# A change to a kernel

A Trainium2 kernel in Tile. Each change is traced through the code before it is run; then its result is given, and at the end why.

## The inputs

From the reference program:

~~~python
D_MODEL = 1024
BATCH = 1
SEQ = 512
DEPTH = 1
FOX_HEADS = 8
FOX_HEAD_DIM = 64
FOX_WIDTH = FOX_HEADS * FOX_HEAD_DIM
Q_BLOCK = 128
SSD_HEADS = 8
SSD_HEAD_DIM = 64
SSD_WIDTH = SSD_HEADS * SSD_HEAD_DIM
SSD_GROUPS = 2
SSD_STATE = 64
SSD_CONV = 4
SSD_CHUNK = 128
SSD_CONV_DIM = SSD_WIDTH + 2 * SSD_GROUPS * SSD_STATE
S5_GROUP = 16
S5_WIDTH = 512
S5_GROUPS = S5_WIDTH // S5_GROUP
S5_STATE = 64
D_FF = 2816
FFN_CONV = 3
N_BRANCH = 3
BRANCH_WIDTH = 512
ALPHA = (2 * DEPTH) ** 0.25
BETA = (8 * DEPTH) ** -0.25
LN_EPS = 1e-5
RMS_EPS = 1e-5
D_IN_PROJ = 3 * FOX_WIDTH + FOX_HEADS + SSD_WIDTH + SSD_CONV_DIM + SSD_HEADS + S5_WIDTH + N_BRANCH * D_MODEL
kernel_name = "fox_ssd_s5_gated_hybrid_deepnorm"
_first_inputs = setup_inputs
_narrow_inputs = setup_inputs
~~~

The reference program's inputs, by name, type and shape:

~~~text
x: float32 [1, 512, 1024]
w_in: float32 [1, 1024, 6416]
fox_f_bias: float32 [1, 8]
ssd_conv_w: float32 [1, 4, 768]
ssd_conv_b: float32 [1, 768]
ssd_dt_bias: float32 [1, 8]
ssd_a_log: float32 [1, 8]
ssd_d: float32 [1, 8]
ssd_norm_w: float32 [1, 512]
s5_a_re: float32 [1, 32, 64]
s5_a_im: float32 [1, 32, 64]
s5_b_re: float32 [1, 32, 64, 16]
s5_b_im: float32 [1, 32, 64, 16]
s5_c_re: float32 [1, 32, 16, 64]
s5_c_im: float32 [1, 32, 16, 64]
s5_log_step: float32 [1, 32]
s5_d: float32 [1, 512]
s5_w_glu: float32 [1, 512, 512]
s5_b_glu: float32 [1, 512]
w_branch: float32 [1, 3, 512, 1024]
b_gate: float32 [1, 3, 1024]
w_out: float32 [1, 1024, 1024]
ln1_g: float32 [1, 1024]
ln1_b: float32 [1, 1024]
ffn_w_up: float32 [1, 1024, 5632]
ffn_conv_w: float32 [1, 3, 5632]
ffn_conv_b: float32 [1, 5632]
ffn_w_down: float32 [1, 2816, 1024]
ln2_g: float32 [1, 1024]
ln2_b: float32 [1, 1024]
~~~

## The kernel

This version passes the check below. Parts that the changes do not touch are left out, as marked.

~~~python
from contextlib import ExitStack
import numpy as np
import concourse.bass as bass
import concourse.tile as tile
from concourse import mybir
from concourse._compat import with_exitstack
F32 = mybir.dt.float32
F32R = mybir.dt.float32r
I32 = mybir.dt.int32
AF = mybir.ActivationFunctionType
ALU = mybir.AluOpType
AX = mybir.AxisListType
P = 128
L = 512
D = 1024
KT = D // P
NB = L // P
H = 8
DFF = 2816
NF = DFF // P
ALPHA = 2.0 ** 0.25
EPS = 1e-5
BIG = 1e30
GELU_C = 0.7978845608028654
LOG1P = [2.0 / 1, 2.0 / 3, 2.0 / 5, 2.0 / 7, 2.0 / 9, 2.0 / 11, 2.0 / 13, 2.0 / 15]
TWO_PI_HI = 6.28125
TWO_PI_MID = 0.0019340515136718750
TWO_PI_LO = 1.2556659146e-06
INV_TWO_PI = 0.15915494309189535
MAGIC = 12582912.0
PI_SAFE = 3.1415925
EXP_LO, EXP_HI = -87.0, 88.0
LOG2E = 1.4426950408889634
LN2_HI, LN2_LO = 0.693359375, -2.12194440e-4
EXP_C = [1.0, 1.0, 1 / 2, 1 / 6, 1 / 24, 1 / 120, 1 / 720, 1 / 5040]
COLS = {}
_c = 0
for _n, _w in [("b_gate", 24), ("ssd_w", 24), ("ssd_b", 6), ("norm_w", 4), ("b_glu", 4),
               ("ln1_g", 8), ("ln1_b", 8), ("ffn_w", 132), ("ffn_b", 44),
               ("a_re", 32), ("a_im", 32), ("log_step", 32), ("sgn", 2), ("a_log", 8), ("ssd_d", 8)]:
    COLS[_n] = (_c, _c + _w)
    _c += _w
NCOLS = _c
NSLOT = 60
AHEAD = 3
ORDER = ("xbc0 xbc1 xbc2 xbc3 xbc4 z xbc5 v qk0 qk1 qk2 qk3".split() + ["g"] * 12 + ["glu0", "glu1"] + ["g"] * 12)
DNLAG = 2
class Stream:
    def __init__(self, tc, raw, ring, ahead, plan, slots, keep):
        self.tc, self.nc, self.raw, self.ring, self.ahead = tc, tc.nc, raw, ring, ahead
        self.slots, self.keep = slots, keep
        self.plan, self.out, self.made, self.used = plan, [], 0, 0
    def prefetch(self, n):
        nc = self.nc
        while self.made < min(n, len(self.plan)):
            key, src = self.plan[self.made]
            w = self.raw.tile([P, 1024], F32, name="wraw", tag="wraw")
            if self.made:
                nc.sync.dma_start(out=w, in_=src)
            else:
                hi = self.ring.tile([P, 1024], F32R, name="whi", tag="whi")
                lo = self.ring.tile([P, 1024], F32R, name="wlo", tag="wlo")
                for hf in range(2):
                    h_ = slice(hf * 512, (hf + 1) * 512)
                    nc.sync.dma_start(out=w[:, h_], in_=src[:, h_])
                    nc.scalar.activation(hi[:, h_], w[:, h_], AF.Copy)
                    nc.vector.tensor_tensor(out=lo[:, h_], in0=w[:, h_], in1=hi[:, h_].bitcast(F32), op=ALU.subtract)
                    if not hf:
                        self.between()
                r = (hi, lo)
            if key in self.keep:
                r = []
                for hf in range(2):
                    hi, lo = (self.slots.tile([P, 512], F32R, name="wk" + c_, tag="s2") for c_ in "hl")
                    ws = w[:, hf * 512:(hf + 1) * 512]
                    nc.scalar.activation(hi, ws, AF.Copy)
                    nc.vector.tensor_tensor(out=lo, in0=ws, in1=hi.bitcast(F32), op=ALU.subtract)
                    r.append((hi, lo))
            elif self.made:
                hi = self.ring.tile([P, 1024], F32R, name="whi", tag="whi")
                lo = self.ring.tile([P, 1024], F32R, name="wlo", tag="wlo")
                nc.scalar.activation(hi, w, AF.Copy)
                nc.vector.tensor_tensor(out=lo, in0=w, in1=hi.bitcast(F32), op=ALU.subtract)
                r = (hi, lo)
            self.out.append(r)
            self.made += 1
    def get(self, *key):
        assert self.plan[self.used][0] == key, (self.plan[self.used][0], key)
        self.prefetch(self.used + 1 + self.ahead)
        self.used += 1
        return self.out[self.used - 1]
@with_exitstack
def hybrid_trunk_kernel(ctx: ExitStack, tc: tile.TileContext, a, out):
    nc = tc.nc
    pe, dve, act, pool, sp = nc.tensor, nc.vector, nc.scalar, nc.gpsimd, nc.sync
    const = ctx.enter_context(tc.tile_pool(name="const", bufs=1))
    rawp = ctx.enter_context(tc.tile_pool(name="rawp", bufs=2))
    ringp = ctx.enter_context(tc.tile_pool(name="ringp", bufs=4))
    accp = ctx.enter_context(tc.tile_pool(name="accp", bufs=4, space=bass.MemoryType.PSUM))
    psp = ctx.enter_context(tc.tile_pool(name="psp", bufs=4, space=bass.MemoryType.PSUM))
    tiny = ctx.enter_context(tc.tile_pool(name="tiny", bufs=1))
    xpool = ctx.enter_context(tc.tile_pool(name="xpool", bufs=4))
    half = ctx.enter_context(tc.tile_pool(name="half", bufs=NSLOT))
    def acc(shape=(P, 512)):
        return accp.tile(list(shape), F32, name="acc", tag="acc")
    def ps(shape=(P, 512)):
        return psp.tile(list(shape), F32, name="ps", tag="ps")
    def s2(shape, dt=F32, name="s2"):
        return half.tile(list(shape), dt, name=name, tag="s2")
    def pair(name):
        return s2([P, L], F32R, name=name + "h"), s2([P, L], F32R, name=name + "l")
    def x_tiles(name):
        t = [tuple(xpool.tile([P, 4, L], F32R, name=name + c_, tag="x8") for c_ in "hl") for _ in range(2)]
        return t, [(t[k // 4][0][:, k % 4, :], t[k // 4][1][:, k % 4, :]) for k in range(KT)]
    def small(shape, name, dt=F32):
        return const.tile(list(shape), dt, name=name, tag=name)
    def tmp(shape, name, bufs=2):
        return tiny.tile(list(shape), F32, name=name, tag=name, bufs=bufs)
    def tt(o, x, y, op, eng=None):
        (eng or dve).tensor_tensor(out=o, in0=x, in1=y, op=op)
    def ts(o, x, s1, op0, s2_=None, op1=None, eng=None):
        if op1 is None:
            (eng or dve).tensor_scalar(out=o, in0=x, scalar1=s1, scalar2=None, op0=op0)
        else:
            (eng or dve).tensor_scalar(out=o, in0=x, scalar1=s1, scalar2=s2_, op0=op0, op1=op1)
    def stt(o, x, s, y, op0, op1):
        dve.scalar_tensor_tensor(out=o, in0=x, scalar=s, in1=y, op0=op0, op1=op1)
    def split(hi, lo, x, scale=None):
        if scale is None:
            act.activation(hi, x, AF.Copy)
            tt(lo, x, hi.bitcast(F32), ALU.subtract)
        else:
            act.activation(hi, x, AF.Copy, scale=scale)
            stt(lo, x, scale, hi.bitcast(F32), ALU.mult, ALU.subtract)
    def mm3(o, w, x, first, last):
        pe.matmul(o, w[0], x[0], start=first, stop=False)
        pe.matmul(o, w[0], x[1], start=False, stop=False)
        pe.matmul(o, w[1], x[0], start=False, stop=last)
    def col(n, i, j=None):
        c0 = COLS[n][0]
        return cols[:, c0 + i:c0 + (i + 1 if j is None else j)]
    def last1(x):
        return x.rearrange("p (a o) -> p a o", o=1)
    plan = [(("u", j), a["w_u"][j]) for j in range(4)]
    gates = [(r, j) for j in range(KT) for r in range(3)]
    def tiles_of(tok, gi):
        n_, j = tok.rstrip("0123456789"), int(tok.lstrip("abcdefghijklmnopqrstuvwxyz") or 0)
        if n_ in ("z", "v"):
            return [((n_, i), a["w_" + n_][i]) for i in range(4)]
        if n_ == "g":
            r, j = gates[gi]
            return [(("gate", r, j), a["w_gate"][8 * r + j])]
        return [((c_, j), a["w_" + c_][j]) for c_ in (n_ if n_ == "qk" else [n_])]
    gi = 0
    for tok in ORDER:
        plan += tiles_of(tok, gi)
        gi += tok == "g"
    assert gi == len(gates)
    plan += [(("br", r, i), a["w_branch"][r, i]) for i in range(4) for r in range(3)]
    plan += [(("out", k), a["w_out"][k]) for k in range(KT)]
    for j in range(NF):
        plan += [(("val", j), a["w_up"][j]), (("ffg", j), a["w_up"][NF + j])]
        if j % 2 and j >= 2 * DNLAG + 1:
            plan += [(("dn", 0, j // 2 - DNLAG), a["w_dn"][0, j // 2 - DNLAG])]
    plan += [(("dn", 0, i), a["w_dn"][0, i]) for i in range(NF // 2 - DNLAG, NF // 2)]
    NR = 4
    keep = {("out", k) for k in range(KT)}
    plan += [(("dn", 1, i), a["w_dn"][1, i]) for i in range(NF // 2 - NR)]
    W = Stream(tc, rawp, ringp, AHEAD, plan, half, keep)
    _, xp = x_tiles("xt")
    fdw = s2([P, KT, 16], name="fdw")
    fd = s2([P, KT, 32], F32R, name="fd")
    xraw = {}
    def load_x(k):
        xraw[k] = s2([P, L], name="xraw")
        sp.dma_start(out=xraw[k], in_=a["xT"][k])
    wz = s2([P, P], name="wz")
    dve.memset(wz, 0.0)
    wps = ps([P, P])
    for i in range(8):
        pe.matmul(wps, wz, wz, start=True, stop=True)
    with tc.high_priority():
        load_x(0)
        sp.dma_start(out=fdw, in_=a["w_fd"])
        split(xp[0][0], xp[0][1], xraw[0])
        split(fd[:, :, 0:16], fd[:, :, 16:32], fdw)
    def second_x():
        load_x(1)
        split(xp[1][0], xp[1][1], xraw[1])
    W.between = second_x
    W.prefetch(1)
    load_x(2)
    split(xp[2][0], xp[2][1], xraw[2])
    W.prefetch(2)
    load_x(3)
# ... lines 196 to 199 left out
    def gemm_T(wid, consume):
        wh, wl = W.get(*wid)
        o = acc()
        for k in range(KT):
            s = slice(k * P, (k + 1) * P)
            mm3(o, (wh[:, s], wl[:, s]), xp[k], k == 0, k == KT - 1)
            if k == 3:
                yield
        with tc.high_priority():
            consume(o)
        yield
    def gemm_N(nm, consume):
        o = [acc() for _ in range(NB)]
        for k in range(KT):
            if k % 2 == 0:
                wh, wl = W.get(nm, k // 2)
            s = slice((k % 2) * 512, (k % 2 + 1) * 512)
            for b in range(NB):
                t = slice(b * P, (b + 1) * P)
                xh, xl = xp[k][0][:, t], xp[k][1][:, t]
                pe.matmul(o[b], xh, wh[:, s], start=(k == 0), stop=False)
                pe.matmul(o[b], xh, wl[:, s], start=False, stop=False)
                pe.matmul(o[b], xl, wh[:, s], start=False, stop=(k == KT - 1))
            if k < KT - 1:
                yield
        with tc.high_priority():
            for b in range(NB):
                consume(b, o[b])
        yield
    def fill_first():
        fps = ps([32, L])
        o = [acc() for _ in range(4)]
        for i in range(4):
            W.ahead = 1 if i < 2 else AHEAD
            wh, wl = W.get("u", i)
            for kk in range(2):
                k = 2 * i + kk
                if k + 3 < KT:
                    split(xp[k + 3][0], xp[k + 3][1], xraw[k + 3])
                if k + 4 < KT:
                    load_x(k + 4)
                if k == 2:
                    sp.dma_start(out=fdc, in_=a["fd_cols"])
                    sp.dma_start(out=cols, in_=a["cols"])
                    sp.dma_start(out=ident, in_=a["ident"])
# ... lines 245 to 254 left out
        sp.dma_start(out=tri, in_=a["tri"])
# ... lines 256 to 262 left out
    V = {}
# ... lines 264 to 269 left out
    def fd_task():
        fd_y = V.pop("fd_y")
        y_ps = ps([P, 4, 16])
        for b in range(NB):
            pe.matmul(y_ps[:, b, :], fd_y[:, b * P:(b + 1) * P], fdc[:, 3:19], start=True, stop=True)
        S64 = [P, 64]
        yk = tmp(S64, "fdyk", 1)
        dve.tensor_copy(yk, y_ps.rearrange("p a b -> p (a b)"))
        e_, s_, s2_, p_ = (tmp(S64, "fd" + c_, 1) for c_ in "espq")
        stt(e_, yk, -1.0, yk, ALU.mult, ALU.max)
        act.activation(e_, e_, AF.Exp, scale=-1.0)
        wd = small([P, 16], "wd")
        dve.memset(wd[:, 0:8], -1.0)
        act.activation(wd[:, 8:16], col("a_log", 0, 8), AF.Exp)
        ts(wd[:, 8:16], wd[:, 8:16], -1.0, ALU.mult)
        yield 1
        ts(s_, e_, 2.0, ALU.add)
        dve.reciprocal(s_, s_)
        tt(s_, s_, e_, ALU.mult)
        tt(s2_, s_, s_, ALU.mult)
        ts(p_, s2_, LOG1P[7], ALU.mult)
        for c_ in (6, 5, 4, 3, 2, 1):
            stt(p_, p_, LOG1P[c_], s2_, ALU.add, ALU.mult)
        stt(p_, p_, LOG1P[0], s_, ALU.add, ALU.mult)
        stt(spl.rearrange("p a b -> p (a b)"), yk, 0.0, p_, ALU.max, ALU.add)
        ld = small([P, 4, 16], "ld")
        tt(ld, spl, wd.rearrange("p (o a) -> p o a", o=1).to_broadcast([P, 4, 16]), ALU.mult)
        yield 1
        ld_ps = ps([16, L])
        for b in range(NB):
            pe.transpose(ld_ps[:, b * P:(b + 1) * P], ld[:, b, :], ident)
        ones = small([16, P], "ones")
        dve.memset(ones, 1.0)
        cum = s2([16, L], name="cum")
        init = None
        for b in range(NB):
            s = slice(b * P, (b + 1) * P)
            if b:
                init = tmp([16, 1], "cini", 4)
                tt(init, cum[:, b * P - 1:b * P], fdc[0:16, 2:3], ALU.mult)
            dve.tensor_tensor_scan(out=cum[:, s], data0=ones, data1=ld_ps[:, s],
                                   initial=init if b else 0.0, op0=ALU.mult, op1=ALU.add)
        yield 1
        sp.dma_start(out=drc, in_=cum)
        ct_ps = ps([P, 4, 16])
        for b in range(NB):
            pe.transpose(ct_ps[:, b, :], cum[:, b * P:(b + 1) * P], ident[0:16, 0:16])
        dve.tensor_copy(cumt, ct_ps)
        ts(hbg, col("b_glu", 0, 4), 0.5, ALU.mult)
        ts(hb_gate, col("b_gate", 0, 24), 0.5, ALU.mult)
        V["cum"] = True
        yield 1
    G32 = [P, 32]
    SC = {}
    drg = tc.dram_tile([240, 4 * P], F32, name="drg")
    sg_neg, sg_pos = col("sgn", 0), col("sgn", 1)
    def exp_acc(o, x):
        k, r, p, keep = (tmp(G32, "ex" + c_, 1) for c_ in "krpm")
        ki = tiny.tile(G32, I32, name="exi", tag="exi", bufs=1)
# ... lines 329 to 342 left out
    def cmul(orr, oi, ar, ai, br, bi, shape, eng):
        t_ = s2([P, 4] + list(shape[1:]))
        t1, t2, t3, t4 = (t_[:, i] for i in range(4))
        tt(t1, ar, br, ALU.mult, eng)
        tt(t2, ai, bi, ALU.mult, eng)
        tt(t3, ar, bi, ALU.mult, eng)
        tt(t4, ai, br, ALU.mult, eng)
        tt(orr, t1, t2, ALU.subtract, eng)
        tt(oi, t3, t4, ALU.add, eng)
    raw = {}
    def s5_load():
        for n in ("b1", "b2", "c1", "c2"):
            raw[n] = s2([P, 32, 16], name="s5" + n)
            sp.dma_start(out=raw[n], in_=a["s5_" + n])
        SC["dsk"] = dsk = s2([P, 4, P], name="s5dsk")
        sp.dma_start(out=dsk[96:128], in_=a["s5_dskip"])
        zer = s2([112, 4 * P], name="zer")
        pool.memset(zer, 0.0)
        sp.dma_start(out=drg[128:240, :], in_=zer)
        yield 1
    def s5_const():
# ... lines 364 to 366 left out
        are, aim = col("a_re", 0, 32), col("a_im", 0, 32)
# ... lines 368 to 387 left out
        tt(q_["ai"], q_["mag"], q_["sn"], ALU.mult)
        ts(q_["nre"], q_["ar"], 1.0, ALU.subtract)
        tt(q_["den"], q_["lre"], q_["lre"], ALU.mult)
        tt(q_["x"], aim, aim, ALU.mult)
# ... lines 392 to 398 left out
        tt(q_["y"], q_["nre"], aim, ALU.mult)
        tt(q_["x"], q_["x"], q_["y"], ALU.subtract)
        tt(q_["ki"], q_["x"], q_["r2"], ALU.mult)
        yield 1
        def bc(x, n):
            return x.to_broadcast([P, 32, n])
# ... lines 405 to 415 left out
        tt(bb1, bb1, t1, ALU.add)
        tt(bb2, bb2, t2, ALU.subtract)
        Tr, Ti = s2([P, 32, 9], name="s5Tr"), s2([P, 32, 9], name="s5Ti")
        dve.memset(Tr[:, :, 8:9], 1.0)
# ... lines 420 to 431 left out
        def square():
            nonlocal ur, ui
            vr, vi = tmp(G32, "s5ur", 3), tmp(G32, "s5ui", 3)
            cmul(vr, vi, ur, ui, ur, ui, G32, pool)
            ur, ui = vr, vi
# ... lines 437 to 457 left out
    def s5_prep(qt):
        Tr, Ti, c1, c2, dsk = (SC[n] for n in ("Tr", "Ti", "c1", "c2", "dsk"))
        gr = slice(8 * qt, 8 * qt + 8)
        SH = [P, 4, 8, 16]
        def halves(name):
            return [s2(SH, name=name) for _ in range(2)]
        def outer(o, j0, x, y, eng):
            for v_ in range(2):
                g4 = slice(8 * qt + 4 * v_, 8 * qt + 4 * v_ + 4)
                def pw(t_):
                    return t_[:, g4, j0:j0 + 8].rearrange("p a (b o) -> p a b o", o=1).to_broadcast(SH)
                def ch(m):
                    return m[:, g4].rearrange("p a (o b) -> p a o b", o=1).to_broadcast(SH)
                u1 = s2(SH)
                tt(u1, pw(Ti), ch(y), ALU.mult, eng)
                tt(o[v_], pw(Tr), ch(x), ALU.mult, eng)
                yield 1
                tt(o[v_], o[v_], u1, ALU.add, eng)
                yield 1
        im_ = halves("s5I")
        yield from outer(im_, 1, SC["bb1"], SC["bb2"], dve)
        iv = [im_[g // 4][:, g % 4].rearrange("p s h -> p (s h)") for g in range(8)]
        yield 1
        g_ps = ps([P, 8, 16])
        for g in range(8):
            pe.matmul(g_ps[:, g, :], iv[g], c1[:, 8 * qt + g, :], start=True, stop=True)
        gsb = s2([P, 8, 16], name="s5g")
        act.copy(gsb, g_ps)
        it = []
        for v_ in range(2):
            tp = ps([P, 4, P])
            for j in range(4):
                pe.transpose(tp[:, j, :], iv[4 * v_ + j], ident)
            i_ = s2([P, 4, P], name="s5IT")
            act.copy(i_, tp)
            it += [i_[:, j] for j in range(4)]
        tt(gsb[96:128], gsb[96:128], dsk[96:128, qt].rearrange("p (a c) -> p a c", a=8), ALU.add)
        sp.dma_start(out=drg[0:128, P * qt:P * qt + P], in_=gsb.rearrange("p a c -> p (a c)"))
        (fr, fi), (hr, hi_) = SC["ph"]
        E8 = [P, 8, 8, 8]
        er, ei = s2([P, 8, 64], name="s5Er"), s2([P, 8, 64], name="s5Ei")
        ta, tb = s2(E8), s2(E8)
        def lo8(m):
            return m[:, gr].rearrange("p g (o b) -> p g o b", o=1).to_broadcast(E8)
        def hi8(m):
            return m[:, gr].rearrange("p g (a o) -> p g a o", o=1).to_broadcast(E8)
        er4, ei4 = (m.rearrange("p g (a b) -> p g a b", b=8) for m in (er, ei))
        tt(ta, hi8(hr), lo8(fr), ALU.mult, pool)
        tt(er4, hi8(hi_), lo8(fi), ALU.mult, pool)
        tt(er4, ta, er4, ALU.subtract, pool)
        tt(tb, hi8(hr), lo8(fi), ALU.mult, pool)
        tt(ei4, hi8(hi_), lo8(fr), ALU.mult, pool)
# ... lines 510 to 515 left out
        for v_ in range(2):
            mt = s2([P, 8, 64], name="s5Mt")
            sp.dma_start(out=mt, in_=bass.AP(drg.tensor, drg.offset + P * qt + 64 * v_,
                                             [[4 * P, P], [16 * 4 * P, 8], [1, 64]]))
            mts.append(mt)
# ... lines 521 to 528 left out
        ov = [om[g // 4][:, g % 4].rearrange("p t h -> p (t h)") for g in range(8)]
        s5m[qt] = (mm_, it, ov, er, ei, rho)
        yield 1
    def u_consume(qt, o):
        up = s2([P, 8, 64], name="up")
        act.copy(up.rearrange("p s c -> p c s"), o.rearrange("p (c s) -> p c s", s=8))
        dru = tc.dram_tile([P, 512], F32, name="dru%d" % qt)
        sp.dma_start(out=dru, in_=up.rearrange("p s c -> p (s c)"))
        s5u[qt] = dru
    def u_load(qt):
        uu = s2([P, 8, 64], name="s5U")
        src = s5u[qt].rearrange("(g h) (s c) -> s h g c", h=16, c=64)
        for s_ in range(8):
            sp.dma_start(out=uu[16 * s_:16 * s_ + 16], in_=src[s_])
        s5u[qt] = uu
    LOH, HIH = slice(0, 64), slice(64, 128)
    def s5_run(qt):
        while qt not in s5m:
            yield 1
        u_load(qt)
        yield 2
        mm_, it, om, er, ei, rho = s5m.pop(qt)
        uu = s5u.pop(qt)
        v = ps([P, 8, 64])
        for g in range(8):
            pe.matmul(v[:, g, :], it[g], uu[:, g, :], start=True, stop=True)
        vs = s2([P, 8, 64], name="s5V")
        act.copy(vs[LOH], v[HIH])
        act.copy(vs[HIH], v[LOH])
        w = s2([P, 8, 64], name="s5W")
        tt(w, v, er, ALU.mult)
        tt(vs, vs, ei, ALU.mult)
        tt(w, w, vs, ALU.add)
        sc = s2([P, 512], name="s5S")
        dve.tensor_tensor_scan(out=sc, data0=rho.rearrange("p a c -> p (a c)"), data1=w.rearrange("p a c -> p (a c)"),
                               initial=0.0, op0=ALU.mult, op1=ALU.add)
        yield 2
        sw = s2([P, 512], name="s5Sw")
        act.copy(sw[LOH], sc[HIH])
        act.copy(sw[HIH], sc[LOH])
        xx = s2([P, 8, 64], name="s5X")
        dve.memset(xx[:, :, 0:1], 0.0)
        sv, swv = (m.rearrange("p (a c) -> p a c", c=64) for m in (sc, sw))
        x1_, c63 = xx[:, :, 1:64], slice(0, 63)
        tt(x1_, sv[:, :, c63], er[:, :, c63], ALU.mult)
        tt(swv[:, :, c63], swv[:, :, c63], ei[:, :, c63], ALU.mult)
        tt(x1_, x1_, swv[:, :, c63], ALU.subtract)
        yield 4
        y = ps([P, 8, 64])
        for g in range(8):
            pe.matmul(y[:, g, :], mm_[g], uu[:, g, :], start=True, stop=False)
            pe.matmul(y[:, g, :], om[g], xx[:, g, :], start=False, stop=True)
        ysb = s2([P, 8, 64], name="s5Y")
        act.copy(ysb, y)
        yield 4
        dry = tc.dram_tile([P, 512], F32, name="dry%d" % qt)
        dst = dry.rearrange("(g h) (t c) -> t h g c", h=16, c=64)
        for t in range(8):
            sp.dma_start(out=dst[7 - t], in_=ysb[16 * t:16 * t + 16])
        yield 3
        yt = s2([P, 512], name="s5yt")
        sp.dma_start(out=yt, in_=dry)
        yield 3
        g1, g2 = s2([P, 512]), s2([P, 512], name="s5g2")
        tt(g1, yt, yt, ALU.mult, pool)
        ts(g1, g1, 0.044715, ALU.mult, 1.0, ALU.add, eng=pool)
        tt(g1, g1, yt, ALU.mult, pool)
        yield 3
        act.activation(g1, g1, AF.Tanh, scale=GELU_C)
        gy = pair("gy")
        stt(g2, g1, 1.0, yt, ALU.add, ALU.mult)
        split(gy[0], gy[1], g2)
        s5y[qt] = (g2, gy)
        yield 1
    ycT = []
    def glu_unit(i):
        wh, wl = W.get("glu", i)
        for jj in range(2):
# ... lines 607 to 617 left out
            hv, lv = (x_.rearrange("p (c s) -> p c s", s=8) for x_ in ycT[j])
            split(hv, lv, rv, 0.25)
            yield
    xbc, zt = {}, {}
    def xbc_consume(j):
        def f(o):
            c_ = s2([P, L], name="cv")
            act.activation(c_, o, AF.Identity, scale=hw[:, 4 * j + 3:4 * j + 4], bias=hw[:, 24 + j:25 + j])
            for d_ in (1, 2, 3):
                stt(c_[:, d_:], o[:, :L - d_], hw[:, 4 * j + 3 - d_:4 * j + 4 - d_], c_[:, d_:], ALU.mult, ALU.add)
            th = s2([P, L], name="cvt")
            act.activation(th, c_, AF.Tanh)
            r = s2([P, L], name="xbc")
            stt(r, th, 1.0, c_, ALU.add, ALU.mult)
            xbc[j] = r
        return f
    def z_consume(b, o):
        th = s2([P, L], name="zth")
        act.activation(th, o, AF.Tanh, scale=0.5)
        z_ = s2([P, L], name="z")
        stt(z_, th, 1.0, o, ALU.add, ALU.mult)
        zt[b] = z_
# ... lines 640 to 642 left out
    def b8(x, n=64):
        return last1(x).to_broadcast([P, 8, n])
    def ssd_chunk(c):
        t = slice(c * P, (c + 1) * P)
        arow = [s2([P, 4, P], name="arow") for _ in range(2)]
        for g in range(2):
            sp.dma_start(out=arow[g], in_=drc[8 + 4 * g:12 + 4 * g, t].rearrange("h (o l) -> o h l", o=1)
                         .broadcast_to([P, 4, P]))
        acs = cumt[:, c, 8:16]
        cbp = [ps([P, P]) for _ in range(2)]
        for g in range(2):
            r = slice(64 * g, 64 * g + 64)
            pe.matmul(cbp[g], xbc[4][r, t], xbc[5][r, t], start=True, stop=True)
        cbm = s2([P, 2, P], name="cbm")
        for g in range(2):
# ... lines 658 to 665 left out
        tt(xd, xv, b8(col("ssd_d", 0, 8)), ALU.mult)
        if c < NB - 1:
            bps = ps([P, P])
            pe.transpose(bps, xbc[4][:, t], ident)
            bsb = s2([P, P], name="bsb")
            act.copy(bsb, bps)
        yield 3
        df = []
        for g in range(2):
            d_ = s2([P, 4, P], name="df")
            for h in range(4):
                ts(d_[:, h, :], arow[g][:, h, :], acs[:, 4 * g + h:4 * g + h + 1], ALU.subtract, 0.0, ALU.min)
            act.activation(d_, d_, AF.Exp)
            df.append(d_)
            yield 1
        ea = tmp([P, 8], "ea")
        act.activation(ea, acs, AF.Exp)
        if c < NB - 1:
            de = tmp([P, 8], "de")
            for g in range(2):
                tt(de[:, 4 * g:4 * g + 4], arow[g][:, :, P - 1], acs[:, 4 * g:4 * g + 4], ALU.subtract)
            act.activation(de, de, AF.Exp)
            cd = tmp([P, 4], "cd")
            for g in range(2):
                r = slice(64 * g, 64 * g + 64)
                act.activation(cd[r], arow[g][r, :, P - 1], AF.Exp)
        yield 2
        for g in range(2):
            tt(df[g], df[g], cbm[:, g, :].rearrange("p (o l) -> p o l", o=1).to_broadcast([P, 4, P]), ALU.mult)
        if c < NB - 1:
            xde = s2(S8, name="xde")
            tt(xde, xdt, b8(de), ALU.mult, pool)
        yield 1
        yp = ps([P, 8, 64])
        for h in range(8):
            pe.matmul(yp[:, h, :], df[h // 4][:, h % 4, :], xdt[:, h, :], start=True, stop=True)
        ysum = s2(S8, name="ysum")
        tt(ysum, yp, xd, ALU.add)
        if c:
            yo = [ps([P, 4, 64]) for _ in range(2)]
            for g in range(2):
                r = slice(64 * g, 64 * g + 64)
                pe.matmul(yo[g].rearrange("p a b -> p (a b)"), xbc[5][r, t],
                          st["s"][r].rearrange("p a b -> p (a b)"), start=True, stop=True)
            yof = s2(S8, name="yof")
            for g in range(2):
                h4 = slice(4 * g, 4 * g + 4)
                tt(yof[:, h4], yo[g], last1(ea[:, h4]).to_broadcast([P, 4, 64]), ALU.mult)
            tt(ysum, ysum, yof, ALU.add)
        if c < NB - 1:
            sps = ps([P, 4, 64])
            for g in range(2):
                r = slice(64 * g, 64 * g + 64)
                pe.matmul(sps[r].rearrange("p a b -> p (a b)"), bsb[:, r],
                          xde[:, 4 * g:4 * g + 4, :].rearrange("p a b -> p (a b)"), start=True, stop=True)
            ns = s2([P, 4, 64], name="st")
            if c == 0:
                dve.tensor_copy(ns, sps)
            else:
                so = s2([P, 4, 64], name="so")
                tt(so, st["s"], last1(cd).to_broadcast([P, 4, 64]), ALU.mult, pool)
                tt(ns, so, sps, ALU.add)
            st["s"] = ns
        yz = s2(S8, name="yz")
        stt(yz.rearrange("p a b -> p (a b)"), ysum.rearrange("p a b -> p (a b)"), 0.5, zt[c], ALU.mult, ALU.mult)
        ss = tmp([P, 2], "ss")
        junk = s2([P, 256], name="junk")
        for g in range(2):
# ... lines 734 to 736 left out
        ts(ss, ss, 1.0 / 256, ALU.mult, EPS, ALU.add, eng=pool)
        rs = tmp([P, 2], "rs")
        tt(rs, ss, mhalf[:, 0:2], ALU.pow, pool)
        yn = s2(S8, name="yn")
# ... lines 741 to 744 left out
    ybT = []
    def yb_task():
        while len(yb_tok) < NB:
            yield 1
        for j in range(4):
            tp = ps([P, L])
            for b in range(NB):
                pe.transpose(tp[:, b * P:(b + 1) * P], yb_tok[b].rearrange("p a b -> p (a b)")[:, j * P:(j + 1) * P],
                             ident)
            r = s2([P, L], name="yT")
            act.activation(r, tp, AF.Copy, scale=col("norm_w", j))
            ybT.append(pair("yb"))
            split(ybT[j][0], ybT[j][1], r)
            if j % 2:
                yield 2
    qT, kT, vt = {}, {}, {}
    HD = (slice(0, 64), slice(64, 128))
    def q_consume(j):
        def f(o):
            for e, r in enumerate(HD):
                q_ = s2([P, L], F32R, name="qT")
                act.mul(q_[r], o[r], -0.125)
                stt(q_[HD[1 - e]], o[r], -0.125, q_[r].bitcast(F32), ALU.mult, ALU.subtract)
                qT[2 * j + e] = q_
        return f
    def k_consume(j):
        def f(o):
            kl = s2([P, L], F32R, name="kl")
            for e, r in enumerate(HD):
                k_ = s2([P, L], F32R, name="kT")
                act.copy(k_[r], o[r])
                act.copy(k_[HD[1 - e]], o[r])
                tt(kl[r], o[r], k_[r].bitcast(F32), ALU.subtract)
                kT[2 * j + e] = (k_, kl)
        return f
    def v_consume(b, o):
        vt[b] = s2([P, L], name="v")
        act.copy(vt[b], o)
    yaT = []
    fx = {}
    fox_units = [(h, i) for h in range(H) for i in range(NB)]
    def fox_rel(u):
        h, i = fox_units[u]
        n = (i + 1) * P
        rel = s2([P, n], name="rel")
        sp.dma_start(out=rel, in_=drc[h:h + 1, 0:n].broadcast_to([P, n]))
        ts(rel, rel, cumt[:, i, h:h + 1], ALU.subtract, eng=pool)
        pool.affine_select(out=rel[:, i * P:n], in_=rel[:, i * P:n], pattern=[[-1, P]], compare_op=ALU.is_ge,
                           fill=BIG, base=0, channel_multiplier=1)
        fx["rel", u] = rel
    def fox_score(u):
        h, i = fox_units[u]
        n = (i + 1) * P
        r = HD[h % 2]
        sps = ps([P, n])
        pe.matmul(sps, qT[h][:, i * P:n], kT[h][0][:, 0:n], start=True, stop=False)
        pe.matmul(sps, qT[h][r, i * P:n], kT[h][1][r, 0:n], start=False, stop=True)
        if i == 0:
            fx["sm", h] = tmp([P, 4], "sm", 3)
        sc = s2([P, n], name="sc")
        mn = tmp([P, 1], "mn", 4)
        dve.tensor_tensor_reduce(out=sc, in0=sps, in1=fx.pop(("rel", u)), scale=1.0, scalar=3e38,
                                 op0=ALU.add, op1=ALU.min, accum_out=mn)
        act.activation(sc, sc, AF.Exp, scale=-1.0, bias=mn, accum_out=fx["sm", h][:, i:i + 1])
        fx["sc", u] = sc
    def fox_tr(u):
        h, i = fox_units[u]
        n = (i + 1) * P
        sc = fx.pop(("sc", u))
        tp = ps([P, n])
        for b in range(i + 1):
            pe.transpose(tp[:, b * P:(b + 1) * P], sc[:, b * P:(b + 1) * P], ident)
        pt = s2([P, n], name="pt")
        act.copy(pt, tp)
        fx["pt", u] = pt
    def fox_pv(u):
        h, i = fox_units[u]
        if i == 0:
            fx["y", h] = ps([P, 4, 64])
        yp = fx["y", h]
        pt = fx.pop(("pt", u))
        for b in range(i + 1):
            pe.matmul(yp[:, i, :], pt[:, b * P:(b + 1) * P], vt[b][:, 64 * h:64 * h + 64],
                      start=(b == 0), stop=(b == i))
        if i == NB - 1:
            rc = tmp([P, 4], "rc")
            dve.reciprocal(rc, fx.pop(("sm", h)))
            if h % 2 == 0:
                fx["ya", h // 2] = s2([P, 4, 2, 64], name="ya")
            tt(fx["ya", h // 2][:, :, h % 2, :], fx.pop(("y", h)), last1(rc).to_broadcast([P, 4, 64]), ALU.mult)
    def fox_out(j):
        ya = fx.pop(("ya", j))
        tp = ps([P, L])
        for b in range(NB):
            pe.transpose(tp[:, b * P:(b + 1) * P], ya[:, b].rearrange("p a b -> p (a b)"), ident)
        yaT.append(pair("ya"))
        r = s2([P, L], name="yaf")
        act.copy(r, tp)
        split(yaT[j][0], yaT[j][1], r)
    def fox_task():
        nu = len(fox_units)
        pend = []
        for u in range(-6, nu + 6):
            if 0 <= u - 4 < nu:
                fox_pv(u - 4)
                h, i = fox_units[u - 4]
                if i == NB - 1 and h % 2:
                    pend.append((u + 1, h // 2))
            if 0 <= u - 2 < nu:
                fox_tr(u - 2)
            if 0 <= u < nu:
                fox_score(u)
            if 0 <= u + 6 < nu:
                fox_rel(u + 6)
            if pend and u > pend[0][0]:
                fox_out(pend.pop(0)[1])
            if u >= 0:
                yield 1.25
        while pend:
            yield 1
            fox_out(pend.pop(0)[1])
    gt, mT = {}, []
    def gate_consume(r, j):
        def f(o):
            g = s2([P, L], name="gate")
            act.activation(g, o, AF.Tanh, scale=0.5, bias=hb_gate[:, 8 * r + j:8 * r + j + 1])
            gt[r, j] = g
        return f
    def merge(i):
        ybr = [yaT, ybT, ycT]
        m = [None, None]
        for r in range(3):
            wb = W.get("br", r, i)
            for jj in range(2):
                j = 2 * i + jj
                o = acc()
                for k in range(4):
                    s = slice((4 * jj + k) * P, (4 * jj + k + 1) * P)
                    mm3(o, (wb[0][:, s], wb[1][:, s]), ybr[r][k], k == 0, k == 3)
                g = gt.pop((r, j))
                stt(g, g, 1.0, o, ALU.add, ALU.mult)
                if r:
                    tt(g, g, m[jj], ALU.add, dve)
                m[jj] = g
        for jj in range(2):
            mT.append(pair("mT"))
            split(mT[2 * i + jj][0], mT[2 * i + jj][1], m[jj], 0.5)
    def fillers():
        yield from fill_first()
        gi = 0
        for tok in ORDER:
            n_, j = tok.rstrip("0123456789"), int(tok.lstrip("abcdefghijklmnopqrstuvwxyz") or 0)
            if n_ == "xbc":
# ... lines 898 to 901 left out
            elif n_ == "g":
                r, jj = gates[gi]
                gi += 1
                yield from gemm_T(("gate", r, jj), gate_consume(r, jj))
            elif n_ == "glu":
                yield from glu_unit(j)
            else:
                yield from gemm_N(n_, z_consume if n_ == "z" else v_consume)
    def output_and_ffn():
        HS = [slice(0, 512), slice(512, 1024)]
        def bcast_row(nm):
            r = [s2([P, 512], name=nm) for _ in range(2)]
            for hf in range(2):
                sp.dma_start(out=r[hf], in_=a[nm][:, hf * 512:(hf + 1) * 512].broadcast_to([P, 512]))
            return r
        ln1g, ln1b = bcast_row("ln1_g"), bcast_row("ln1_b")
        x1g, x1T = x_tiles("x1T")
        drx = [tc.dram_tile([P, D], F32, name="drx%d" % b) for b in range(NB)]
        def bn(bs, hf, r):
            dve.bn_stats(out=bs[:, hf, :], in_=r)
        def norm_scalars(bs):
            mv = tmp([P, 2], "mv", 4)
            dve.bn_aggr(out=mv, in_=bs)
            rs = tmp([P, 1], "lrs", 4)
            ts(rs, mv[:, 1:2], EPS, ALU.add, eng=pool)
            tt(rs, rs, mhalf[:, 0:1], ALU.pow, pool)
            return mv[:, 0:1], rs
        def norm1(b, o):
            xr = [s2([P, 512], name="xr") for _ in range(2)]
            bs = tmp([P, 2, 6], "bs", 4)
            for hf in range(2):
                sp.dma_start(out=xr[hf], in_=a["x"][b * P:(b + 1) * P, HS[hf]])
            yield 3
            for hf in range(2):
# ... lines 936 to 939 left out
            for hf in range(2):
                ts(xh[hf], xr[hf], mean, ALU.subtract, rs, ALU.mult)
            yield 9
            t = slice(b * P, (b + 1) * P)
            for hf in range(2):
# ... lines 945 to 948 left out
                for kk in range(4):
                    k = 4 * hf + kk
                    if kk % 2:
                        act.activation(f[:, kk, :], tp[:, kk, :], AF.Identity, scale=col("ln1_g", k),
                                       bias=col("ln1_b", k))
                    else:
                        ts(f[:, kk, :], tp[:, kk, :], col("ln1_g", k), ALU.mult, col("ln1_b", k), ALU.add)
                split(x1g[hf][0][:, :, t], x1g[hf][1][:, :, t], f)
            yield 1
            for hf in range(2):
                x1 = s2([P, 512], name="x1")
                tt(x1, xh[hf], ln1g[hf], ALU.mult, pool)
                tt(x1, x1, ln1b[hf], ALU.add, pool)
                sp.dma_start(out=drx[b][:, HS[hf]], in_=x1)
            yield 3
        def out_block(b, wo):
            o = [acc() for _ in range(2)]
            t = slice(b * P, (b + 1) * P)
            for k in range(KT):
                if b == 0:
                    wo.append(W.get("out", k))
                mh, ml = mT[k][0][:, t], mT[k][1][:, t]
                for hf in range(2):
                    wh, wl = wo[k][hf]
                    pe.matmul(o[hf], mh, wh, start=(k == 0), stop=False)
                    pe.matmul(o[hf], mh, wl, start=False, stop=False)
                    pe.matmul(o[hf], ml, wh, start=False, stop=(k == KT - 1))
                yield
            return o
        def advance(g):
            if g is not None:
                if g[1] <= 1:
                    g[1] = next(g[0], 99)
                else:
                    g[1] -= 1
# ... lines 984 to 999 left out
        def conv3(o, ch):
            w0 = 3 * ch
            r = s2([P, L], name="cv3")
            act.activation(r, o, AF.Identity, scale=col("ffn_w", w0 + 2), bias=col("ffn_b", ch))
            for d_ in (1, 2):
                stt(r[:, d_:], o[:, :L - d_], col("ffn_w", w0 + 2 - d_), r[:, d_:], ALU.mult, ALU.add)
            return r
        def ffn_consume(j, ov, og):
            v_ = conv3(ov, j)
            g_ = conv3(og, NF + j)
            act.activation(g_, g_, AF.Silu)
            tt(v_, v_, g_, ALU.mult)
            hT[j] = pair("hT")
            split(hT[j][0], hT[j][1], v_)
        def up(o, wt, t, task=None):
            for k in range(KT):
                s = slice(k * P, (k + 1) * P)
                mm3(o[:, t], (wt[0][:, s], wt[1][:, s]), (x1T[k][0][:, t], x1T[k][1][:, t]), k == 0, k == KT - 1)
                if k % 2:
                    advance(task)
        def down1(o, hh, hl, wh, wl, k):
            pe.matmul(o, hh, wh, start=(k == 0), stop=False)
            pe.matmul(o, hh, wl, start=False, stop=False)
            pe.matmul(o, hl, wh, start=False, stop=(k == NF - 1))
        def down(banks, wt, i):
            for kk in range(2):
                k = 2 * i + kk
                for b in range(NB):
                    t = slice(b * P, (b + 1) * P)
                    for cs, o in banks[b]:
                        wh, wl = (w_[:, kk * 512 + cs.start:kk * 512 + cs.stop] for w_ in wt)
                        down1(o, hT[k][0][:, t], hT[k][1][:, t], wh, wl, k)
# ... lines 1032 to 1044 left out
        for j in range(2, NF):
# ... lines 1046 to 1050 left out
            if j % 2 and j >= 2 * DNLAG + 1:
                if dn0 is None:
                    dn0 = [[(slice(0, 512), ps())] for _ in range(NB)]
                i = j // 2 - DNLAG
                down(dn0, W.get("dn", 0, i), i)
        _, res = x_tiles("res")
        for i in range(NF // 2 - NR, NF // 2):
            w = rawp.tile([P, 1024], F32, name="wraw", tag="wraw")
            sp.dma_start(out=w, in_=a["w_dn"][1, i])
            for kk in range(2):
                r_ = res[2 * (i - NF // 2 + NR) + kk]
                split(r_[0], r_[1], w[:, HS[kk]])
        ln2g, ln2b = bcast_row("ln2_g"), bcast_row("ln2_b")
        for i in range(NF // 2 - DNLAG, NF // 2):
            down(dn0, W.get("dn", 0, i), i)
        QS = [slice(0, 256), slice(256, 512)]
        rr = []
        for b in range(NB):
            r = [s2([P, 512], name="r") for _ in range(2)]
            for hf in range(2):
                sp.dma_start(out=r[hf], in_=drx[b][:, HS[hf]])
            stt(r[0], r[0], ALPHA, dn0[b][0][1], ALU.mult, ALU.add)
            bs = tmp([P, 4, 6], "bs4", 4)
            for q_ in range(2):
                bn(bs, q_, r[0][:, QS[q_]])
            rr.append((r, bs))
        dn1 = [[(slice(0, 512), acc())] for _ in range(NB - 1)]
        dn1.append([(QS[0], acc((P, 256))), (QS[1], ps((P, 256)))])
        for i in range(NF // 2 - NR):
            down(dn1, W.get("dn", 1, i), i)
        for b in range(NB):
            t = slice(b * P, (b + 1) * P)
            r, bs = rr[b]
            for cs, o in dn1[b]:
                for k in range(NF - 2 * NR, NF):
                    wh, wl = (w_[:, cs] for w_ in res[k - NF + 2 * NR])
                    down1(o, hT[k][0][:, t], hT[k][1][:, t], wh, wl, k)
                stt(r[1][:, cs], r[1][:, cs], ALPHA, o, ALU.mult, ALU.add)
                for q_ in range(2):
                    if cs.start <= QS[q_].start < cs.stop:
                        bn(bs, 2 + q_, r[1][:, QS[q_]])
            mean, rs = norm_scalars(bs)
            for hf in range(2):
                stt(r[hf], r[hf], mean, ln2g[hf], ALU.subtract, ALU.mult)
            for hf in range(2):
                for q_ in (QS if b == NB - 1 else [HS[0]]):
                    stt(r[hf][:, q_], r[hf][:, q_], rs, ln2b[hf][:, q_], ALU.mult, ALU.add)
                    sp.dma_start(out=out[b * P:(b + 1) * P, hf * 512 + q_.start:hf * 512 + q_.stop], in_=r[hf][:, q_])
    def memsets():
        pool.memset(mhalf, -0.5)
        yield 1
    tasks = [(0, memsets()), (9, fd_task()), (2, s5_load()), (5, s5_const())]
    tasks += [(13 + 7 * qt, s5_prep(qt)) for qt in range(4)]
    tasks += [(23 + 7 * qt, s5_run(qt)) for qt in range(4)]
    tasks += [(30 + 8 * c, ssd_chunk(c)) for c in range(NB)]
    tasks += [(60, yb_task()), (48, fox_task())]
    def drive(fill, tasks):
        live = [[u, g] for u, g in tasks]
        unit = 0
        for _ in fill:
            for e in list(live):
                if e[0] <= unit:
                    n = next(e[1], None)
                    if n is None:
                        live.remove(e)
                    else:
                        e[0] = unit + n
            unit += 1
        while live:
            for e in list(live):
                if e[0] <= unit:
                    n = next(e[1], None)
                    if n is None:
                        live.remove(e)
                    else:
                        e[0] = unit + n
            unit += 1
    drive(fillers(), tasks)
    for i in range(4):
        merge(i)
    output_and_ffn()
def _tiles_t(w, c0, n):
    k = w.shape[0] // P
    return w[:, c0:c0 + n * P].reshape(k, P, n, P).transpose(2, 1, 0, 3).reshape(n, P, k * P)
def _tiles_n(w, c0):
    n = w.shape[0] // 256
    return w[:, c0:c0 + 512].reshape(n, 2, P, 512).transpose(0, 2, 1, 3).reshape(n, P, 1024)
def _pairs(w):
    n = w.shape[1] // 256
    return w.reshape(4, P, n, 2, P).transpose(2, 1, 3, 0, 4).reshape(n, P, 1024)
def _cols(v):
    return v.reshape(-1, P).T
def layout(i):
# ... lines 1144 to 1147 left out
    d["x"] = c(x)
    d["xT"] = c(x.T).reshape(KT, P, L)
    fd = np.concatenate([w[:, 1536:1544], w[:, 2824:2832]], axis=1)
    d["w_fd"] = c(fd.reshape(KT, P, 16).transpose(1, 0, 2))
    d["w_u"] = c(_tiles_n(w, 2832))
    d["w_xbc"] = c(_tiles_t(w, 2056, 6))
# ... lines 1154 to 1159 left out
    d["w_branch"] = c(np.stack([_pairs(g["w_branch"][0, r]) for r in range(3)]))
    d["w_out"] = c(g["w_out"][0].reshape(KT, P, D))
    d["w_up"] = c(_tiles_t(g["ffn_w_up"][0], 0, 2 * NF))
    dn = g["ffn_w_down"][0]
# ... lines 1164 to 1174 left out
    def dup(m):
        return np.concatenate([m.T, m.T], axis=0)
    def stack(re, im):
        return c(np.concatenate([re.transpose(1, 0, 2), im.transpose(1, 0, 2)], axis=0))
# ... lines 1179 to 1208 left out
def kernel(**inputs):
    import concourse.bacc as bacc
    from concourse.bass_utils import run_bass_kernel_spmd
    nc = bacc.Bacc("TRN2", target_bir_lowering=False, num_devices=1)
    arrays = layout(inputs)
    aps = {k: nc.dram_tensor(k, v.shape, mybir.dt.from_np(v.dtype), kind="ExternalInput").ap()
           for k, v in arrays.items()}
    out = nc.dram_tensor("out", (L, D), F32, kind="ExternalOutput").ap()
    with tile.TileContext(nc) as tc:
        hybrid_trunk_kernel(tc, aps, out)
    r = run_bass_kernel_spmd(nc, [arrays], core_ids=[0])
    return r.results[0]["out"].reshape(1, L, D)
~~~

## The check

Each version is built for the chip and then run in the instruction-level simulator with its race detector on. The run must end, and the outputs must be finite and agree with the reference within bounds. A version can fail by a data race, a semaphore race, a deadlock, NaN or inf, wrong values, a read of memory that it has not written, or a refusal by the build. The simulator fills memory that was never written with NaN and refuses most reads of bytes that still belong to an earlier tile. Tile gives a tile its slot at its first write; tiles of one tag take their slots in the order in which the code first writes them, while other ready work may be reordered; a deadlock over slots is found when the kernel is built.

## Change 1, to the kernel above

~~~diff
--- before.py
+++ after.py
@@ -41,9 +41,9 @@
     COLS[_n] = (_c, _c + _w)
     _c += _w
 NCOLS = _c
-NSLOT = 60
+NSLOT = 62
 AHEAD = 3
-ORDER = ("xbc0 xbc1 xbc2 xbc3 xbc4 z xbc5 v qk0 qk1 qk2 qk3".split() + ["g"] * 12 + ["glu0", "glu1"] + ["g"] * 12)
+ORDER = ("xbc0 xbc1 xbc2 xbc3 xbc4 z xbc5 v qk0 qk1 qk2 qk3".split() + ["g"] * 24 + ["glu0", "glu1"])
 DNLAG = 2
 class Stream:
     def __init__(self, tc, raw, ring, ahead, plan, slots, keep):
@@ -142,7 +142,7 @@
     def last1(x):
         return x.rearrange("p (a o) -> p a o", o=1)
     plan = [(("u", j), a["w_u"][j]) for j in range(4)]
-    gates = [(r, j) for j in range(KT) for r in range(3)]
+    gates = [(r, j) for j in reversed(range(KT)) for r in range(3)]
     def tiles_of(tok, gi):
         n_, j = tok.rstrip("0123456789"), int(tok.lstrip("abcdefghijklmnopqrstuvwxyz") or 0)
         if n_ in ("z", "v"):
@@ -769,12 +769,13 @@
         return f
     def k_consume(j):
         def f(o):
-            kl = s2([P, L], F32R, name="kl")
             for e, r in enumerate(HD):
                 k_ = s2([P, L], F32R, name="kT")
-                act.copy(k_[r], o[r])
-                act.copy(k_[HD[1 - e]], o[r])
-                tt(kl[r], o[r], k_[r].bitcast(F32), ALU.subtract)
+                kl = s2([P, L], F32R, name="kl")
+                for q in HD:
+                    act.copy(k_[q], o[r])
+                for q in (r, HD[1 - e]):
+                    tt(kl[q], o[r], k_[r].bitcast(F32), ALU.subtract)
                 kT[2 * j + e] = (k_, kl)
         return f
     def v_consume(b, o):
@@ -795,14 +796,13 @@
     def fox_score(u):
         h, i = fox_units[u]
         n = (i + 1) * P
-        r = HD[h % 2]
         sps = ps([P, n])
-        pe.matmul(sps, qT[h][:, i * P:n], kT[h][0][:, 0:n], start=True, stop=False)
-        pe.matmul(sps, qT[h][r, i * P:n], kT[h][1][r, 0:n], start=False, stop=True)
+        for m in range(2):
+            pe.matmul(sps, qT[h][:, i * P:n], kT[h][m][:, 0:n], start=(m == 0), stop=(m == 1))
         if i == 0:
             fx["sm", h] = tmp([P, 4], "sm", 3)
         sc = s2([P, n], name="sc")
-        mn = tmp([P, 1], "mn", 4)
+        mn = tmp([P, 1], "mn", 5)
         dve.tensor_tensor_reduce(out=sc, in0=sps, in1=fx.pop(("rel", u)), scale=1.0, scalar=3e38,
                                  op0=ALU.add, op1=ALU.min, accum_out=mn)
         act.activation(sc, sc, AF.Exp, scale=-1.0, bias=mn, accum_out=fx["sm", h][:, i:i + 1])
@@ -868,11 +868,23 @@
         def f(o):
             g = s2([P, L], name="gate")
             act.activation(g, o, AF.Tanh, scale=0.5, bias=hb_gate[:, 8 * r + j:8 * r + j + 1])
-            gt[r, j] = g
+            if j < 2:
+                gt[r, j] = g
+            else:
+                gt[r, j] = tc.dram_tile([P, L], F32, name="drt%d_%d" % (r, j))
+                act.dma_start(out=gt[r, j], in_=g)
         return f
+    def gates_load(i):
+        for r in range(3):
+            for j in (2 * i, 2 * i + 1):
+                g = s2([P, L], name="gate")
+                sp.dma_start(out=g, in_=gt[r, j])
+                gt[r, j] = g
     def merge(i):
         ybr = [yaT, ybT, ycT]
         m = [None, None]
+        if i < 3:
+            gates_load(i + 1)
         for r in range(3):
             wb = W.get("br", r, i)
             for jj in range(2):
@@ -1100,10 +1112,10 @@
         pool.memset(mhalf, -0.5)
         yield 1
     tasks = [(0, memsets()), (9, fd_task()), (2, s5_load()), (5, s5_const())]
-    tasks += [(13 + 7 * qt, s5_prep(qt)) for qt in range(4)]
-    tasks += [(23 + 7 * qt, s5_run(qt)) for qt in range(4)]
-    tasks += [(30 + 8 * c, ssd_chunk(c)) for c in range(NB)]
-    tasks += [(60, yb_task()), (48, fox_task())]
+    tasks += [(14 + 15 * qt, s5_prep(qt)) for qt in range(4)]
+    tasks += [(30 + 15 * qt, s5_run(qt)) for qt in range(4)]
+    tasks += [(31 + 11 * c, ssd_chunk(c)) for c in range(NB)]
+    tasks += [(70, yb_task()), (44, fox_task())]
     def drive(fill, tasks):
         live = [[u, g] for u, g in tasks]
         unit = 0
~~~

### Trace

1. The diff, in order.
 - `NSLOT` goes from 60 to 62. `ORDER` puts all 24 `g` tokens before `glu0 glu1`, and `gates` runs j from 7 down to 0.
 - `k_consume` writes one full `kl` per head instead of one per pair.
 - `fox_score` contracts all 128 partitions in both matmuls. `mn` has 5 buffers.
 - `gate_consume` sends gates with j >= 2 to DRAM tiles `drt*`, and `gates_load` brings them back in `merge`.
 - Start units change: `s5_prep` 14+15qt, `s5_run` 30+15qt, `ssd_chunk` 31+11c, `fox_task` 44, `yb_task` 70.

2. Space. An `s2` slot is 512 fp32, 2048 B, so two more cost 4096 B. Large pools: raw 2x4 KiB, ring 8x4 KiB, x 4x8 KiB, half 124 KiB, total 196 KiB. About 208 KiB are usable according to the Trainium skill's SBUF page. The const and tiny pools sit partly in omitted lines, so the sum cannot be closed. The printed ones (`cols` 1472 B, the fd tiles, `ld`, `ones`) are small, and 12 KiB remain for them.

3. Does the weight plan still match? `plan` and `fillers` both walk `ORDER` and `gates`, so the assert in `get` sees the same keys. Closed.

4. Score arithmetic. For head e, rows r of `qT` hold q high and the other half holds q low. `k_` has k high in both halves. The new `kl` has k low in both. Both matmuls sum to (qh+ql)kh + (qh+ql)kl. The added ql*kl term is correct. In `k_consume`, `k_[r]` is written before either subtraction reads it, and both halves of `kl` are written. `start=(m == 0)` and `stop=(m == 1)` keep one group. Closed.

5. Gates through DRAM. `merge(0)` uses j=0,1, which stay in SBUF. `merge(i)` for i=0,1,2 loads pairs (2,3), (4,5), (6,7), each before its use. The store is from the scalar queue and the load from sync. Both touch one tracked DRAM tile, so Tile supplies the wait for completion. Both DMAs are [128,512] fp32 copies without a cast, legal on those queues. Closed.

6. Does `glu` find `s5y[3]`? Taking `fill_first` as 8 yields (partly left out), xbc0-4 end at unit 18, z at 26, xbc5 at 28, v at 36, qk at 52, and 24 gates at 100. `s5_run(3)` goes 75, 77, 79, 83, 87, 90, 93, 96 and stores `s5y[3]` at 96, before 100. This holds if `s5m[3]` exists at 75; prep 3 starts at 59 with roughly a dozen yields, some of them omitted.

7. Are q and k ready for fox at 44? `qk0` ends at 39. Each `yield 1.25` resumes two integer units later, since `e[0] <= unit` is tested on whole units. So u runs at 44+2u. Head 2 is reached at u=8, unit 60, long after qk1 at 43. Closed.

8. Can the 62 slots of tag `s2` carry the new overlap? First writes happen in code order. If more than 62 tiles are alive in that order and their last readers need tiles first written later, no slot is freed. The place to count is where fox, S5 preparation and SSD overlap, which earlier was kept short.

9. Calibration on the passing version near unit 50 (fox u=1). q/k tiles: 17. v: 4. rel and sc: 8. `s5_run(3)`: mm 2, om 2, uu, er, ei, `s5S` = 8. `s5_run(2)` and `s5_run(1)`: 2. `s5y[0]`: 3. SSD chunk 2 with xbc 6, zt 2, state, 2 token outputs and about 8 temporaries: 19. Total 61, about the limit of 60. By then `s5_prep(3)`, started at 34, is past, so the S5 constants no longer count. The approximate count agrees with the constant.

10. The changed version at unit 60.
 - Fox u=8: heads 0 and 1 are scored. Six heads keep q, k, kl: 18. v 4. rel 9 to 14: 6. sc and pt at least 1 each, `ya` 1. Sum 31.
 - `s5m[2]`, started at 44 and consumed from 60: mm 2, it 2, om 2, er, ei: 8.
 - `s5_prep(3)`, started at 59: `s5I` 1.
 - Constants that `s5_prep(3)` still reads: Tr, Ti, bb1, bb2, c1, c2, dsk: 7. If `ph` and rho are `s2` tiles they add more (omitted).
 - `s5y[0]`, stored at 51: g2 and a pair, 3, held until `glu` at 100.
 - SSD: chunk 3 starts at 64, so xbc stays 6. zt 2, outputs 2, state 1, df 2, xdt 1: 14.
 - Sum 31+8+1+7+3+14 = 64, leaving out cbm, xd, bsb, xde, u1, the `s5_run(1)` tile and a gate.
 That is above 62 at the low end and about 74 with the temporaries.

11. Could later readers run early and free some? A q/k reader in `fox_score` writes `sps`, whose reader writes a later `sc`. A v reader needs a later `pt`. `s5m[2]` readers need `uu`, first written at this point. xbc readers in chunk 3 write later tiles. `s5y[0]` readers in `glu` write later tiles too. None of these tiles' last readers can go ahead of the waiting first write. The suspicion stands.

12. A second sample at unit 51: q/k/kl 21, v 4, fox tiles 10, constants 7, prep 2 about 6, run 1 about 6, `s5y[0]` 3, xbc 6, zt 2, others 4: about 69. The excess is not tied to one unit. Stretching S5 preparation to 15 units keeps the constants alive beside the full set of q, k, kl, while the gates sent to DRAM relieve only a later phase.

13. After the fill, `merge` holds 24 branch tiles, at most 12 gates, up to 16 `mT` and 12 `out` tiles, not all at once. The `merge(3)` start is 24+6+12, with 12 more from prefetch: 54. This part fits.

14. Weighing. Arithmetic, DRAM ordering and keys close. The one fault is slot demand above 62 around units 51 to 60, which the build would report as a deadlock. Omitted lines in `ssd_chunk` and `s5_prep` leave some uncertainty in the count. The `glu` margin of four units is a lesser risk. The forecast is a deadlock over `s2` slots.

Verdict before the run: it deadlocks (chance of passing: 32 in 100).

### Result

The version deadlocked.

~~~text
DeadlockException: Deadlock detected!
Tile ea_2853 (needed by I-2854, InstActivation from kernel.py::682) is waiting for a slot of tag 'ea' (without tag= or offset=, a tile's tag is its name) of pool 'tiny' (bufs=2); all of that tag's slots are held by ea_1816, ea_2311.
Tile s5U_1711 (needed by I-1712, InstDMACopy from kernel.py::542) is waiting for a slot of tag 's2' of pool 'half' (bufs=62); all of that tag's slots are held by arow_1568, arow_1569, bsb_1590, cbm_1576, kT_1464, kT_1470, kT_1604, kT_1610, kl_1465, kl_1471, kl_1605, kl_1611, qT_1400, qT_1403, qT_1532, qT_1535, qT_1702, qT_1705, rel_1646, rel_1652, rel_1658, rel_1664, rel_1670, rel_1684, s5Ei_1299, s5Er_1298, s5IT_1287, s5IT_1294, s5I_1635, s5M_1518, s5M_1538, s5O_1374, s5O_1375, s5Ti_472, s5Tr_471, s5bb1_458, s5bb2_459, s5c1_215, s5c2_217, s5dsk_219, s5f_597, s5f_644, s5rho_1308, s5yt_1709, sc [cut]
Tile acc_2154 (needed by I-2155, InstMatmult from kernel.py::136) is waiting for a slot of tag 'acc' (without tag= or offset=, a tile's tag is its name) of pool 'accp' (bufs=4); all of that tag's slots are held by acc_1738, acc_1831, acc_1942, acc_2050.
Tile whi_2210 (needed by I-2212, InstActivation from kernel.py::82) is waiting for a slot of tag 'whi' (without tag= or offset=, a tile's tag is its name) of pool 'ringp' (bufs=4); all of that tag's slots are held by whi_1827, whi_1938, whi_2046, whi_2150.
Tile wraw_2367 (needed by I-2368, InstDMACopy from kernel.py::59) is waiting for a slot of tag 'wraw' (without tag= or offset=, a tile's tag is its name) of pool 'rawp' (bufs=2); all of that tag's slots are held by wraw_2208, wraw_2292.
If the tiles on a line above must be live at the same time, raise bufs= for their tag or give some of them another tag.
  line 1229, in kernel: with tile.TileContext(nc) as tc:
~~~

## Trying a fix

Step 12 found this fault: all 62 slots of tag s2 are held when s5U_1711 needs one. The names match its overlap: s5Tr_471, s5c1_215, s5f_597, kl_1611 and rel_1684, all kept alive by the stretched S5 starts. The list is cut.

~~~diff
--- before.py
+++ after.py
@@ -855,6 +855,6 @@
             if 0 <= u < nu:
                 fox_score(u)
-            if 0 <= u + 6 < nu:
-                fox_rel(u + 6)
+            if 0 <= u + 3 < nu:
+                fox_rel(u + 3)
             if pend and u > pend[0][0]:
                 fox_out(pend.pop(0)[1])
@@ -1113,8 +1113,8 @@
         yield 1
     tasks = [(0, memsets()), (9, fd_task()), (2, s5_load()), (5, s5_const())]
-    tasks += [(14 + 15 * qt, s5_prep(qt)) for qt in range(4)]
-    tasks += [(30 + 15 * qt, s5_run(qt)) for qt in range(4)]
-    tasks += [(31 + 11 * c, ssd_chunk(c)) for c in range(NB)]
-    tasks += [(70, yb_task()), (44, fox_task())]
+    tasks += [(13 + 7 * qt, s5_prep(qt)) for qt in range(4)]
+    tasks += [(23 + 7 * qt, s5_run(qt)) for qt in range(4)]
+    tasks += [(30 + 8 * c, ssd_chunk(c)) for c in range(NB)]
+    tasks += [(70, yb_task()), (48, fox_task())]
     def drive(fill, tasks):
         live = [[u, g] for u, g in tasks]
~~~

The earlier starts, which fitted 60 slots, end S5 preparation before all q and k tiles are alive. Against that version the per-head kl adds two slots before unit 48 and at most four after it; three fewer rel tiles leave one. Both stay within the two added slots, and the spilled gates lower the later count. The remaining risks are the SBUF total with 62 slots and a fault beyond the fill that the deadlock hid. Chance of passing: 80 in 100.

The patched version passed the check.

The run confirms that the patch cures the deadlock; it was not run on a chip. "all kept alive by the stretched S5 starts" is false of `kl_1611` and `rel_1684`, which wait for attention reads. "adds two slots before unit 48" is also false: `qk2` ends at unit 47, so three pairs have an extra `kl` by then, one more than the two added slots. That the earlier phase fits is therefore shown by the run and not by that count. That S5 preparation ends in time rests on left-out yields. The patch gives up the wider S5 and SSD spacing, the attention start at 44 and half the `rel` lead. Neither hunk was tested alone.

## Why change 1 failed

A slot of one tag is freed only once its tile's last access, a read or a write, has finished. If for every holder that access also needs a tile of that tag whose first write comes after the blocked one, the ring stays full. Before the change, the last S5 preparation started at 34 and `fox_task` at 48, with one `kl` per pair of heads, so the constants overlapped fewer q, k and attention tiles.

On a chip. The build stops while the instructions are being ordered, so no program exists and nothing reaches a chip.

The trace in hindsight. Step 8 asked the right question, and steps 10 to 12 reached the overlap that fills the ring.

Step 14's "around units 51 to 60" is false as to where it stops. The blocked `u_load` is likely that of `s5_run(1)`, started at 45, with 14 q/k/kl tiles printed rather than step 12's 21. The samples at 51 and 60 were never reached.

The message settles step 10's open doubt: `s5rho` and `s5f` are `s2` tiles, so its prepared set of 8 is 9 and the 7 constants of steps 10 and 12 are at least 9. The totals in steps 9, 10 and 12 rested partly on left-out lines, and the total in step 9 was an estimate.

The patched version passes with 62 slots, so the space of step 2 and the `merge` phase of step 13 fit there. It starts `s5_run(3)` at 44, so step 6's margin of four units stays untested.

To carry over. When a change moves task starts or adds tiles under one shared tag, count the live tiles wherever new ones are first written, including long-lived constants, and begin with the earliest overlap. Then ask whether any holder's last reader can run without a later first write.
